# Chunked reload of the residual stream alongside the output-projection weights, with a staggered first pair of output tiles

A Trainium2 kernel in raw Bass, reviewed for correctness before it was run.

## The reference

~~~python
import math
import jax, jax.numpy as jnp
from jax import lax
import numpy as np
D_MODEL = 1024
BATCH = 1
SEQ = 512
DEPTH = 2
GRID_W = 64
CTX_LEN = 256
HEAD_DIM = 64
GQA_Q_HEADS = 8
GQA_KV_HEADS = 2
GQA_GROUP = GQA_Q_HEADS // GQA_KV_HEADS
DIFF_HEADS = 4
DIFF_V_DIM = 2 * HEAD_DIM
CONV_CH = 512
CONV_WIDTH = 31
D_FF = -(-8 * D_MODEL // (3 * 256)) * 256
Q_BLOCK = 128
ROPE_THETA = 10000.0
EPS = 1e-6
ATTN_SCALE = HEAD_DIM ** -0.5
GQA_Q_W = GQA_Q_HEADS * HEAD_DIM
GQA_KV_W = GQA_KV_HEADS * HEAD_DIM
DIFF_QK_W = DIFF_HEADS * 2 * HEAD_DIM
DIFF_V_W = DIFF_HEADS * DIFF_V_DIM
CONV_IN_W = 2 * CONV_CH
IN_WIDTHS = (GQA_Q_W, GQA_KV_W, GQA_KV_W, DIFF_QK_W, DIFF_QK_W, DIFF_V_W, CONV_IN_W)
D_IN = sum(IN_WIDTHS)
IN_OFFSETS = tuple(int(v) for v in np.cumsum(IN_WIDTHS)[:-1])
N_BRANCH = 3
kernel_name = "hybrid_gqa_diffattn_conformer_prefix_dit"
def rms_norm(x, g):
    xf = x.astype(jnp.float32)
    y = xf * lax.rsqrt(jnp.mean(xf * xf, axis=-1, keepdims=True) + EPS)
    return (y * g.astype(jnp.float32)).astype(x.dtype)
def layer_norm(x, g, b):
    xf = x.astype(jnp.float32)
    mu = jnp.mean(xf, axis=-1, keepdims=True)
    xc = xf - mu
    var = jnp.mean(xc * xc, axis=-1, keepdims=True)
    y = xc * lax.rsqrt(var + EPS) * g.astype(jnp.float32) + b.astype(jnp.float32)
    return y.astype(x.dtype)
def modulate(h, shift, scale):
    return h * (1 + scale) + shift
def axial_rope_tables(n_tokens):
    rows = n_tokens // GRID_W
    row = jnp.repeat(jnp.arange(rows, dtype=jnp.float32), GRID_W)
    col = jnp.tile(jnp.arange(GRID_W, dtype=jnp.float32), rows)
    n_freq = HEAD_DIM // 4
    inv = ROPE_THETA ** (-jnp.arange(n_freq, dtype=jnp.float32) / n_freq)
    ang = jnp.stack([row[:, None] * inv, col[:, None] * inv], axis=1)
    return jnp.cos(ang), jnp.sin(ang)
def apply_axial_rope(x, cos, sin):
    n_freq = HEAD_DIM // 4
    mid = (1,) * (x.ndim - 3)
    cb = cos.reshape((cos.shape[0],) + mid + (2, n_freq))
    sb = sin.reshape((sin.shape[0],) + mid + (2, n_freq))
    xf = x.astype(jnp.float32).reshape(x.shape[:-1] + (2, 2, n_freq))
    x1 = xf[..., 0, :]
    x2 = xf[..., 1, :]
    out = jnp.stack([x1 * cb - x2 * sb, x2 * cb + x1 * sb], axis=-2)
    return out.reshape(x.shape).astype(x.dtype)
def project_heads(p, g_q_gqa, g_k_gqa, g_q_diff, g_k_diff, rope):
    B, T, _ = p.shape
    gq, gk, gv, dq, dk, dv, cu = jnp.split(p, IN_OFFSETS, axis=-1)
    gq = rms_norm(gq.reshape(B, T, GQA_KV_HEADS, GQA_GROUP, HEAD_DIM), g_q_gqa)
    gk = rms_norm(gk.reshape(B, T, GQA_KV_HEADS, HEAD_DIM), g_k_gqa)
    gv = gv.reshape(B, T, GQA_KV_HEADS, HEAD_DIM)
    dq = rms_norm(dq.reshape(B, T, DIFF_HEADS, 2, HEAD_DIM), g_q_diff)
    dk = rms_norm(dk.reshape(B, T, DIFF_HEADS, 2, HEAD_DIM), g_k_diff)
    dv = dv.reshape(B, T, DIFF_HEADS, DIFF_V_DIM)
    if rope is not None:
        cos, sin = rope
        gq = apply_axial_rope(gq, cos, sin)
        gk = apply_axial_rope(gk, cos, sin)
        dq = apply_axial_rope(dq, cos, sin)
        dk = apply_axial_rope(dk, cos, sin)
    return gq, gk, gv, dq, dk, dv, cu
def gqa_attend(q, k, v):
    s = jnp.einsum('bqkgd,btkd->bkgqt', q * ATTN_SCALE, k).astype(jnp.float32)
    p = jax.nn.softmax(s, axis=-1).astype(v.dtype)
    return jnp.einsum('bkgqt,btkd->bqkgd', p, v)
def diff_attend(q, k, v, lam):
    s = jnp.einsum('bqhmd,bthmd->bhmqt', q * ATTN_SCALE, k).astype(jnp.float32)
    p = jax.nn.softmax(s, axis=-1)
    w = (p[:, :, 0] - lam * p[:, :, 1]).astype(v.dtype)
    return jnp.einsum('bhqt,bthe->bqhe', w, v)
def blocked_queries(fn, q):
    B, T = q.shape[:2]
    nb = T // Q_BLOCK
    qb = jnp.moveaxis(q.reshape((B, nb, Q_BLOCK) + q.shape[2:]), 1, 0)
    ob = lax.map(fn, qb)
    return jnp.moveaxis(ob, 0, 1).reshape((B, T) + ob.shape[3:])
def depthwise_conv(u, w, b):
    out = lax.conv_general_dilated(
        u, w[:, None, :].astype(u.dtype), window_strides=(1,),
        padding=[(CONV_WIDTH // 2, CONV_WIDTH // 2)],
        dimension_numbers=('NWC', 'WIO', 'NWC'),
        feature_group_count=u.shape[-1])
    return out + b
def conformer_conv(cu, w_dw, b_dw, g_ln, b_ln, w_c):
    a, g = jnp.split(cu, 2, axis=-1)
    u = a * jax.nn.sigmoid(g)
    u = depthwise_conv(u, w_dw, b_dw)
    u = jax.nn.silu(layer_norm(u, g_ln, b_ln))
    return u @ w_c
def merge_branches(h, o_gqa, o_diff, cu, lam_init, g_subln, w_a, w_b, w_dw, b_dw, g_ln, b_ln, w_c,
                   w_gate, b_gate, w_out):
    B, T, _ = h.shape
    y_a = o_gqa.reshape(B, T, GQA_Q_W) @ w_a
    o_diff = rms_norm(o_diff, g_subln) * (1.0 - lam_init)
    y_b = o_diff.reshape(B, T, DIFF_V_W) @ w_b
    y_c = conformer_conv(cu, w_dw, b_dw, g_ln, b_ln, w_c)
    gates = jax.nn.sigmoid(h @ w_gate + b_gate)
    g_a, g_b, g_c = jnp.split(gates, N_BRANCH, axis=-1)
    return (g_a * y_a + g_b * y_b + g_c * y_c) @ w_out
def swiglu(h, w_in, w_out):
    g, u = jnp.split(h @ w_in, 2, axis=-1)
    return (jax.nn.silu(g) * u) @ w_out
def setup_inputs(seed: int = 0) -> dict:
    key = jax.random.key(seed)
    ks = jax.random.split(key, 32)
    f32 = jnp.float32
    nrm = lambda k, shape, s: jax.random.normal(k, shape, f32) * s
    gain = lambda k, shape: 1.0 + 0.02 * jax.random.normal(k, shape, f32)
    L = DEPTH
    return {
        "x": nrm(ks[0], (BATCH, SEQ, D_MODEL), 1.0),
        "c": nrm(ks[1], (BATCH, D_MODEL), 1.0),
        "ctx": nrm(ks[2], (BATCH, CTX_LEN, D_MODEL), 1.0),
        "c_ctx": nrm(ks[3], (D_MODEL,), 1.0),
        "w_mod": nrm(ks[4], (L, D_MODEL, 6 * D_MODEL), 0.5 * D_MODEL ** -0.5),
        "b_mod": nrm(ks[5], (L, 6 * D_MODEL), 0.02),
        "g_norm1": gain(ks[6], (L, D_MODEL)),
        "w_in": nrm(ks[7], (L, D_MODEL, D_IN), D_MODEL ** -0.5),
        "w_gate": nrm(ks[8], (L, D_MODEL, N_BRANCH * D_MODEL), D_MODEL ** -0.5),
        "b_gate": nrm(ks[9], (L, N_BRANCH * D_MODEL), 0.02),
        "g_q_gqa": gain(ks[10], (L, HEAD_DIM)),
        "g_k_gqa": gain(ks[11], (L, HEAD_DIM)),
        "g_q_diff": gain(ks[12], (L, HEAD_DIM)),
        "g_k_diff": gain(ks[13], (L, HEAD_DIM)),
        "lambda_q1": nrm(ks[14], (L, HEAD_DIM), 0.1),
        "lambda_k1": nrm(ks[15], (L, HEAD_DIM), 0.1),
        "lambda_q2": nrm(ks[16], (L, HEAD_DIM), 0.1),
        "lambda_k2": nrm(ks[17], (L, HEAD_DIM), 0.1),
        "g_subln": gain(ks[18], (L, DIFF_V_DIM)),
        "w_dw": nrm(ks[19], (L, CONV_WIDTH, CONV_CH), CONV_WIDTH ** -0.5),
        "b_dw": nrm(ks[20], (L, CONV_CH), 0.02),
        "g_conv_ln": gain(ks[21], (L, CONV_CH)),
        "b_conv_ln": nrm(ks[22], (L, CONV_CH), 0.02),
        "w_a": nrm(ks[23], (L, GQA_Q_W, D_MODEL), GQA_Q_W ** -0.5),
        "w_b": nrm(ks[24], (L, DIFF_V_W, D_MODEL), DIFF_V_W ** -0.5),
        "w_c": nrm(ks[25], (L, CONV_CH, D_MODEL), CONV_CH ** -0.5),
        "w_out": nrm(ks[26], (L, D_MODEL, D_MODEL), D_MODEL ** -0.5),
        "g_norm2": gain(ks[27], (L, D_MODEL)),
        "w_ffn_in": nrm(ks[28], (L, D_MODEL, 2 * D_FF), D_MODEL ** -0.5),
        "w_ffn_out": nrm(ks[29], (L, D_FF, D_MODEL), D_FF ** -0.5),
    }
def reference(x, c, ctx, c_ctx, w_mod, b_mod, g_norm1, w_in, w_gate, b_gate,
              g_q_gqa, g_k_gqa, g_q_diff, g_k_diff,
              lambda_q1, lambda_k1, lambda_q2, lambda_k2, g_subln,
              w_dw, b_dw, g_conv_ln, b_conv_ln, w_a, w_b, w_c, w_out,
              g_norm2, w_ffn_in, w_ffn_out):
    n_lat = x.shape[1]
    rope = axial_rope_tables(n_lat)
    xc = ctx
    for l in range(DEPTH):
        last = l == DEPTH - 1
        lam_init = 0.8 - 0.6 * math.exp(-0.3 * l)
        lam = (jnp.exp(jnp.sum(lambda_q1[l].astype(jnp.float32) * lambda_k1[l].astype(jnp.float32)))
               - jnp.exp(jnp.sum(lambda_q2[l].astype(jnp.float32) * lambda_k2[l].astype(jnp.float32)))
               + lam_init)
        mod = jax.nn.silu(c) @ w_mod[l] + b_mod[l]
        sh1, sc1, gt1, sh2, sc2, gt2 = jnp.split(mod[:, None, :], 6, axis=-1)
        mod_c = jax.nn.silu(c_ctx) @ w_mod[l] + b_mod[l]
        csh1, csc1, cgt1, csh2, csc2, cgt2 = jnp.split(mod_c, 6, axis=-1)
        qk_gains = (g_q_gqa[l], g_k_gqa[l], g_q_diff[l], g_k_diff[l])
        branch_w = (g_subln[l], w_a[l], w_b[l], w_dw[l], b_dw[l], g_conv_ln[l], b_conv_ln[l], w_c[l],
                    w_gate[l], b_gate[l], w_out[l])
        h = modulate(rms_norm(x, g_norm1[l]), sh1, sc1)
        hc = modulate(rms_norm(xc, g_norm1[l]), csh1, csc1)
        gq, gk, gv, dq, dk, dv, cu = project_heads(h @ w_in[l], *qk_gains, rope)
        gqc, gkc, gvc, dqc, dkc, dvc, cuc = project_heads(hc @ w_in[l], *qk_gains, None)
        gk_all = jnp.concatenate([gkc, gk], axis=1)
        gv_all = jnp.concatenate([gvc, gv], axis=1)
        dk_all = jnp.concatenate([dkc, dk], axis=1)
        dv_all = jnp.concatenate([dvc, dv], axis=1)
        o_gqa = blocked_queries(lambda qb: gqa_attend(qb, gk_all, gv_all), gq)
        o_diff = blocked_queries(lambda qb: diff_attend(qb, dk_all, dv_all, lam), dq)
        y = merge_branches(h, o_gqa, o_diff, cu, lam_init, *branch_w)
        if not last:
            oc_gqa = gqa_attend(gqc, gkc, gvc)
            oc_diff = diff_attend(dqc, dkc, dvc, lam)
            yc = merge_branches(hc, oc_gqa, oc_diff, cuc, lam_init, *branch_w)
        x = x + gt1 * y
        if not last:
            xc = xc + cgt1 * yc
        x = x + gt2 * swiglu(modulate(rms_norm(x, g_norm2[l]), sh2, sc2), w_ffn_in[l], w_ffn_out[l])
        if not last:
            xc = xc + cgt2 * swiglu(modulate(rms_norm(xc, g_norm2[l]), csh2, csc2),
                                    w_ffn_in[l], w_ffn_out[l])
    return x
_drawn_inputs = setup_inputs
def setup_inputs(seed=0):
    import zlib
    import numpy as np
    out = dict(_drawn_inputs(seed))
    spreads = {}
    factors = {'g_norm1': 8.0,
     'b_gate': 8.0,
     'g_q_gqa': 8.0,
     'g_k_gqa': 8.0,
     'g_q_diff': 8.0,
     'g_k_diff': 8.0,
     'lambda_q1': 3.426,
     'lambda_k1': 4.061,
     'lambda_q2': 3.51,
     'lambda_k2': 4.711,
     'g_subln': 8.0,
     'b_dw': 8.0,
     'g_conv_ln': 8.0,
     'b_conv_ln': 8.0,
     'g_norm2': 6.657}
    for name, (base, spread) in spreads.items():
        noise = np.random.default_rng([zlib.crc32(name.encode()), seed]).standard_normal(out[name].shape)
        drawn = base * np.exp(spread * noise) if base else spread * noise
        out[name] = __import__('jax').numpy.asarray(drawn.astype(out[name].dtype))
    for name, factor in factors.items():
        out[name] = (out[name] * factor).astype(out[name].dtype)
    return out
~~~

## The kernel before

This version passed the check below.

Parts that the change does not touch are left out, as marked.

~~~python
from contextlib import ExitStack, contextmanager
import math
import numpy as np
import concourse.bass as bass
from concourse import mybir
F32 = mybir.dt.float32
F32R = mybir.dt.float32r
ALU = mybir.AluOpType
ACT = mybir.ActivationFunctionType
AX_X = mybir.AxisListType.X
P = 128
D = 1024
KC = D // P
DEPTH = 2
LAT, CTX = 512, 256
TOK = LAT + CTX
HEAD = 64
GRID_W = 64
THETA = 10000.0
EPS = 1e-6
CONV_CH, TAPS = 512, 31
CC = CONV_CH // P
PAD = TAPS // 2
TAPS4 = 8
UW = PAD + LAT + PAD + CTX + PAD + 1
D_FF = 2816
FC = D_FF // P
HEADS = 8
FILL = {
# ... lines 30 to 36 left out
IN_TILES = 26
GROUPS = [(0, 8), (8, 8), (16, 6)]
SLOTS, STAGES = 3, 2
EARLY = 4
AHEAD = [(1, 2, 3), (1, 2, 3, 4)]
LIGHT = [(0, 2), (0, 0), (0, 2), (5, 0)]
HEAD_TAPS = [{7: [(0, 0), (0, 0), (0, 0), (0, 3), (0, 6), (0, 6)]},
             {4: LIGHT, 5: LIGHT, 6: LIGHT, 7: [(0, 3), (0, 3), (0, 4), (0, 4)]}]
MERGE_TAPS = [[3] * 4 + [9] + [8] * 11, [1] * 4 + [7] * 7 + [6] * 5]
MOD_OUT = [8, 6, 0]
MOD_GROUP = 256
MOD_GROUPS = 6 * D // MOD_GROUP
MOD_FIRST = 2 * D // MOD_GROUP
SH1, SC1, GT1, SH2, SC2, GT2 = range(6)
V_C = 0
V_BMOD = V_C + KC * 2
V_G = V_BMOD + DEPTH * 6 * KC * 2
V_BGATE = V_G + DEPTH * 2 * KC * 2
V_GQK = V_BGATE + DEPTH * 24
V_GSUB = V_GQK + DEPTH * 4
V_BDW = V_GSUB + DEPTH
V_GLN = V_BDW + DEPTH * CC
V_BLN = V_GLN + DEPTH * CC
V_LAM = V_BLN + DEPTH * CC
VECS = V_LAM + DEPTH * 4 * HEAD
K_COS, K_SIN, K_ONES, K_BLOCK, K_ID = 0, LAT, 2 * LAT, 2 * LAT + P, 2 * LAT + 2 * P
CONSTS = 2 * LAT + 3 * P
# ... lines 64 to 119 left out
def build(nc, xT, vecs, consts, wdw, w_mod, w_in, w_gate, w_br, w_out, w_fi, w_fo, out):
    x_next = nc.dram_tensor("x_next", (P, KC, LAT), F32).ap()
    with ExitStack() as ctx:
        def sb(name, shape, dt):
            return ctx.enter_context(nc.sbuf_tensor(name, shape, dt))
        sems = {}
        def S(name):
            if name not in sems:
                sems[name] = ctx.enter_context(nc.semaphore("s_" + name))
            return sems[name]
        with nc.sbuf_tensor("FIRST", [P, 2 * MOD_FIRST, KC * P], F32) as FIRST:
            pass
        H = sb("H", [P, 2, KC, TOK], F32R)
        RB = sb("RB", [P, 2 * KC * TOK], F32R)
        WHI = sb("WHI", [P, SLOTS, KC * P], F32R)
        WLO = sb("WLO", [P, SLOTS, KC * P], F32R)
        STG = sb("STG", [P, STAGES, KC * P], F32)
        X = sb("X", [P, KC, TOK], F32)
        M = sb("M", [P, KC * TOK], F32)
        U = sb("U", [P, CC * UW], F32)
        G = sb("G", [P, TOK], F32)
        T = sb("T", [P, TOK], F32)
        R = sb("R", [P, TOK], F32)
        V = sb("V", [P, V_LAM], F32)
        K = sb("K", [P, CONSTS], F32)
        WDW = sb("WDW", [P, DEPTH, CC, 4 * TAPS4], F32)
        MOD = sb("MOD", [P, DEPTH, 6, KC, 2], F32)
        A = sb("A", [P, DEPTH, 2, KC, 2], F32)
        SCX = sb("SCX", [P, 4 * KC + P - 4], F32R)
        NEGLAM = sb("NEGLAM", [P, DEPTH], F32)
        GS = sb("GS", [P, DEPTH], F32)
        EC = sb("EC", [P, 4], F32)
        NM = sb("NM", [P, 4], F32)
        L = sb("L", [P, 4], F32)
        RL = sb("RL", [P, 4], F32)
        RLN = sb("RLN", [P, 2], F32)
        v4 = lambda t, o, a, b: t[:, o:o + a * b].rearrange("p (a b) -> p a b", b=b)
        cat = lambda t, k, n=TOK: v4(t, k * n, 1, n)[:, 0, :]
        QB = RB[:, 0:4 * TOK].rearrange("p (b s t) -> p b s t", b=2, s=2)
        KB = RB[:, 4 * TOK:8 * TOK].rearrange("p (b s t) -> p b s t", b=2, s=2)
        VB = RB[:, 8 * TOK:12 * TOK].rearrange("p (b s k d) -> p b s k d", b=2, s=2, k=6)
        PT = RB[:, 12 * TOK:16 * TOK].rearrange("p (s k q) -> p s k q", s=2, k=6)
        PTS = [[PT[:, s] for s in range(2)],
               [v4(RB, o * TOK, 6, 256) for o in (6, 10)]]
        BR = RB[:, :].rearrange("p (s k t) -> p s k t", s=2, k=KC)
        PAIR = RB[:, :].rearrange("p (i s t) -> p i s t", i=KC, s=2)
        HOME = [0, 3, 5, 1, 2, 4, 6, 7]
        MOD1 = MOD[:, :, :, :, :].rearrange("p l a k s -> p (l a k s)")
        MM = M[:, 0:KC * TOK].rearrange("p (k t) -> p k t", k=KC)
        PR = M[:, 0:4 * TOK].rearrange("p (n t) -> p n t", n=4)
        XG = M[:, 4 * TOK:6 * TOK].rearrange("p (n t) -> p n t", n=2)
        XS = M[:, 6 * TOK:8 * TOK].rearrange("p (n t) -> p n t", n=2)
        OSQ, ORS = T[:, 512:768], T[:, 0:512].rearrange("p (n q) -> p n q", n=2)
        MROW = [R[0:4, 64 + MOD_GROUP * i:64 + MOD_GROUP * (i + 1)] for i in range(2)]
        FROW = [G[0:2, 16 + 256 * i:16 + 256 * (i + 1)] for i in range(2)]
        first = [g for i in range(MOD_FIRST // 2) for g in (i, i + MOD_FIRST // 2)]
        LAMS = U[:, 0:VECS - V_LAM]
        SCX4 = SCX[:, 0:4 * KC].rearrange("p (k s) -> p k s", s=4)
        SC = v4(G, 0, KC, 2)
        LM = R[:, 16:32]
        COS, SIN = K[:, K_COS:K_COS + LAT], K[:, K_SIN:K_SIN + LAT]
        ONES, BLOCK, IDENT = (K[:, o:o + P] for o in (K_ONES, K_BLOCK, K_ID))
        ps = lambda n, w: ctx.enter_context(nc.psum_tensor(n, [P, w], F32))
# ... lines 183 to 250 left out
        def conv_width(l):
            return UW - TAPS if l == 0 else LAT
        def conv_halves(l):
            w = conv_width(l)
# ... lines 255 to 257 left out
        XW = UW - TAPS
        X1 = X[:, :, :].rearrange("p k t -> p (k t)")
        def XC(l, ch):
            if l:
                return X[:, 2 * ch:2 * ch + 2, LAT:TOK]
            return X1[:, ch * XW:ch * XW + conv_width(l)]
        def XC_half(l, ch, i):
            a, w = conv_halves(l)[i]
            return X[:, 2 * ch + i, LAT:TOK] if l else X1[:, ch * XW + a:ch * XW + a + w]
        def XC_piece(l, ch, o, m):
            return XC(l, ch) if l else X1[:, ch * XW + o:ch * XW + o + m]
# ... lines 269 to 278 left out
        def _(sp):
            c = Counts(banks)
            def tile(src, n):
                t = c.at("tile")
                s = t % STAGES
                for h, (a, w) in enumerate(halves(n)):
                    if t >= STAGES:
                        sp.wait_ge(S("w_split"), 2 * (t - STAGES) + h + 1)
                        if h == 0 and tile_width[t - STAGES] < tile_width[t]:
                            sp.wait_ge(S("w_split"), 2 * (t - STAGES) + 2)
                    sp.dma_start(STG[:, s, a:a + w], src[:, a:a + w]).then_inc(S(f"w_load{s}_{h}"), 16)
                c.step("tile")
            def first_groups(i):
                for n in (2 * i, 2 * i + 1):
                    sp.dma_start(FIRST[:, 2 * n:2 * n + 2, :], w_mod[first[n]].rearrange("q p d -> p q d")).then_inc(S(f"f_load{n}"), 16)
            sp.dma_start(V[:, :], vecs[:, 0:V_LAM]).then_inc(S("vecs"), 16)
            sp.dma_start(LAMS, vecs[:, V_LAM:VECS]).then_inc(S("lams"), 16)
            sp.dma_start(K[:, K_ONES:CONSTS], consts[:, K_ONES:CONSTS]).then_inc(S("consts"), 16)
            first_groups(0)
            sp.dma_start(X[:, :, :], xT).then_inc(S("x"), 16)
            for i in range(1, MOD_FIRST // 2):
                first_groups(i)
            mods = 2 * MOD_FIRST
            for l in range(DEPTH):
                for t in [0, 2, 1, 3, *range(4, 10)]:
                    tile(w_in[l, t], KC * P)
                    if l and t == 3:
                        sp.wait_ge(S("x_done"), l)
                        sp.dma_start(x_next, X[:, :, 0:LAT]).then_inc(S("saved"), 16)
                    if l == 0 and t == 2:
                        sp.dma_start(K[:, 0:K_ONES], consts[:, 0:K_ONES]).then_inc(S("angles"), 16)
                        sp.dma_start(WDW[:, :, :, 0:TAPS], wdw).then_inc(S("wdw"), 16)
                for h in range(4):
                    for t in (1, 0, 2, 3):
                        tile(w_in[l, 10 + 4 * h + t], KC * P)
                for kind, b, j in merge_order(l):
                    if kind == "mod":
                        tile(w_mod[mods // 2, b], KC * P)
                        mods += 1
                    elif kind == "gate":
                        tile(w_gate[l, j + b * KC], KC * P)
                    else:
                        tile(w_br[l, j + b * KC], CC * P)
                    if kind == "branch" and (b, j) == (2, KC - 1):
                        sp.wait_ge(S("madd"), madds(l, 2, AHEAD[l][-1]))
                        sp.wait_ge(S("c_split"), CC * (l + 1))
                        if l == 0:
                            sp.dma_start(X[:, :, :], xT).then_inc(S("x"), 16)
                        else:
                            sp.wait_ge(S("saved"), 16)
                            sp.dma_start(X[:, :, 0:LAT], x_next).then_inc(S("x"), 16)
                for j in c.repeat(sp, 4, per_out(l)):
                    for s in range(2):
                        tile(w_out[l, j * 2 + s], KC * P)
                for g, (k0, n) in enumerate(GROUPS):
                    for f in range(n):
                        for s in range(2):
                            if mod_here(l, g, f):
                                tile(w_mod[mods // 2, s], KC * P)
                                mods += 1
                            tile(w_fi[l, f * 2 + (2 * k0 + s)], KC * P)
                    for j in range(KC):
                        if mod_out(l, g, j):
                            tile(w_mod[mods // 2, j % 2], KC * P)
                            mods += 1
                        tile(w_fo[l, j][:, k0 * P:(k0 + n) * P], n * P)
            for j in range(KC):
                sp.wait_ge(S("x_out"), j + 1)
                sp.dma_start(out[:, j, :], X[:, j, 0:LAT]).then_inc(S("stored"), 16)
            sp.wait_ge(S("stored"), 16 * KC)
        @block.gpsimd
        def _(pool):
            c = Counts(banks)
            def split(n):
                t = c.at("tile")
                s, g = t % SLOTS, t % STAGES
                for h, (a, w) in enumerate(halves(n)):
                    pool.wait_ge(S("w_hi"), 2 * t + h + 1)
                    nc.gpsimd.tensor_tensor(WLO[:, s, a:a + w], STG[:, g, a:a + w], WHI[:, s, a:a + w].bitcast(F32),
                                            ALU.subtract).then_inc(S("w_split"), 1)
                c.step("tile")
            nc.gpsimd.memset(EC[:, 0:1], EPS).then_inc(S("ec"), 1)
# ... lines 361 to 387 left out
        def _(pe):
# ... lines 389 to 392 left out
            def open_acc():
# ... lines 394 to 396 left out
                opened["acc"][b] = n + 1
                pe.wait_ge(S(f"acc_free{b}"), n + 1)
                return acc[b]
            def close_acc(mm, b):
                mm.then_inc(S("acc_full"), 1)
                in_use.remove(b)
                banks["acc"].append((b, opened["acc"][b] - 1))
                c.step("acc")
            def open_aux(more=0):
                b = c.at("aux", more) % 2
                n = opened["aux"][b]
                opened["aux"][b] = n + 1
                pe.wait_ge(S(f"aux_free{b}"), n + 1)
                return aux[b]
            def close_aux(mm):
                mm.then_inc(S("aux_full"), 1)
                b = c.at("aux") % 2
                banks["aux"].append((b, opened["aux"][b] - 1))
                c.step("aux")
            def wait_free(kind, *uses):
                for u in uses:
                    b, n = banks[kind][u]
                    pe.wait_ge(S(f"{kind}_free{b}"), n + 2)
            def product(dst, lh, ll, rh, rl, first, last):
                nc.tensor.matmul(dst, lh, rh, start=first, stop=False)
                nc.tensor.matmul(dst, lh, rl, start=False, stop=False)
                return nc.tensor.matmul(dst, ll, rh, start=False, stop=last)
            def wait_half(h):
                pe.wait_ge(S("w_split"), 2 * c.at("tile") + (h + 1))
            def tile(kn, moving, rngs, ready=None, between=None, name=None, where=None, gate=False):
                s = c.at("tile") % SLOTS
                where = where or (len(rngs) - 1, kn // 2)
                for n, (a, w) in enumerate(rngs):
                    dst = open_aux() if gate else open_acc()
                    for k in range(kn):
                        if n == 0 and k in (0, kn // 2):
                            wait_half(k // (kn // 2))
                        if ready and n == 0:
                            pe.wait_ge(S(ready[0]), ready[1] + k + 1)
                        if between and (n, k) == where:
                            between()
                        mm = product(dst[:, 0:w], WHI[:, s, k * P:(k + 1) * P], WLO[:, s, k * P:(k + 1) * P],
                                     moving(0, k)[:, a:a + w], moving(1, k)[:, a:a + w], k == 0, k == kn - 1)
                    at[name, n] = c.at("aux" if gate else "acc")
                    if gate:
                        close_aux(mm)
                    else:
                        close_acc(mm, acc.index(dst))
                tile_end.append(("aux_full", c.at("aux")) if gate else ("acc_full", c.at("acc") + 1))
                c.step("tile")
            def tile_pair(rngs, others, ready, name, other, sem="h_ready"):
                t = c.at("tile")
                dsts = [open_acc() for _ in rngs]
                odsts = [open_aux(n) for n in range(len(others))]
                for k in range(KC):
                    if k in (0, KC // 2):
                        wait_half(k // (KC // 2))
                        pe.wait_ge(S("w_split"), 2 * (t + 1) + k // (KC // 2) + 1)
                    pe.wait_ge(S(sem), ready + k + 1)
                    for i, (dst, (a, w)) in enumerate([*zip(dsts, rngs), *zip(odsts, others)]):
                        s = (t + (i >= len(rngs))) % SLOTS
                        mm = product(dst[:, 0:w], WHI[:, s, k * P:(k + 1) * P], WLO[:, s, k * P:(k + 1) * P],
                                     H[:, 0, k, a:a + w], H[:, 1, k, a:a + w], k == 0, k == KC - 1)
                        if k == KC - 1 and i < len(rngs):
                            at[name, i] = c.at("acc")
                            close_acc(mm, acc.index(dst))
                        elif k == KC - 1:
                            at[other, i - len(rngs)] = c.at("aux")
                            close_aux(mm)
                tile_end.append(("acc_full", c.at("acc") + 1))
                tile_end.append(("aux_full", c.at("aux")))
                c.step("tile", 2)
            def normed(s, k):
                return H[:, s, k, :]
            def mid(s, k):
                return BR[:, s, k, :]
            def gate_tile(l, b, j, between=None, where=None):
                tile(KC, normed, ranges(l, False), between=between, where=where, name=(l, b, j, "gate"), gate=True)
            def branch_tile(l, b, j, between=None):
                tile(CC, lambda s, k: PAIR[:, HOME[4 * (b % 2) + k], s, :], ranges(l, False), name=(l, b, j, "br"),
                     ready=("bsplit", 8 * l + 4 * b) if b < 2 else ("c_split", CC * l), between=between)
            def mod_groups(l, k):
                for _ in range(k if l == 0 else 0):
                    mod_half(0)
                    mod_half(1)
            def turn_pending():
                while c.at("turn") < c.at("mod"):
                    turn_mod()
            def conv_sums(l, k):
                c.step("lsum")
                pe.wait_ge(S("lsum"), c.at("lsum"))
                for i, (a, w) in enumerate(conv_halves(l)):
                    dst = open_acc()
                    at["conv", l, k, i] = c.at("acc")
                    close_acc(nc.tensor.matmul(dst[:, 0:w], ONES, U[:, a:a + w], start=True, stop=True), acc.index(dst))
            def tile_chunks(name, rngs):
                s = c.at("tile") % SLOTS
                for n, (a, w) in enumerate(rngs):
                    dst = open_acc()
                    for k in range(KC):
                        if n == 0 and k in (0, KC // 2):
                            wait_half(k // (KC // 2))
                        mm = product(dst[:, 0:w], WHI[:, s, k * P:(k + 1) * P], WLO[:, s, k * P:(k + 1) * P],
                                     H[:, 0, k, a:a + w], H[:, 1, k, a:a + w], k == 0, k == KC - 1)
                        if k == KC - 1:
                            at[name, n] = c.at("acc")
                            close_acc(mm, acc.index(dst))
                            if n == len(rngs) - 1:
                                tile_end.append(("acc_full", c.at("acc") + 1))
                                c.step("tile")
                        yield
            def mod_half(q):
                g = c.at("mod")
                if q == 0 and g >= 2:
                    pe.wait_ge(S("mod_row"), g)
                s = c.at("tile") % SLOTS
                row = 512 * (g % 2)
                for k in range(4):
                    if k % 2 == 0:
                        wait_half(k // 2)
                    for w in (WHI, WLO):
                        mm = nc.tensor.matmul(sco[0][:, row:row + MOD_GROUP], SCX[:, 4 * (4 * q + k):4 * (4 * q + k) + P],
                                              w[:, s, k * MOD_GROUP:(k + 1) * MOD_GROUP],
                                              start=(q == k == 0 and w is WHI), stop=(q == 1 and k == 3 and w is WLO))
                mm.then_inc(S("mod_full"), 1)
                mod_halves.step("mod")
                tile_end.append(("mod_full", mod_halves.at("mod") + 1))
                c.step("tile")
                c.step("mod", q)
            def turn_mod():
                g = c.at("turn")
                c.step("turn")
                pe.wait_ge(S("mod_row"), g + 2)
                pe.wait_ge(S("mod_sum"), g + 1)
                pe.sem_inc(S("pe_turn"), 1)
                for k in range(2):
                    t = nc.tensor.transpose(sco[1][:, 4 * k:4 * k + 4], MROW[g % 2][:, k * P:(k + 1) * P], IDENT[0:4, 0:4])
                t.then_inc(S("mod_turned"), 1)
            def head_sums(p, n, name, uses, kind="acc"):
                wait_free(kind, *uses)
                for i, (a, w) in enumerate(halves(n)):
                    at[name, i] = c.at("aux")
                    close_aux(nc.tensor.matmul(open_aux()[:, 0:w], BLOCK, XS[:, p, a:a + w], start=True, stop=True))
            def turn_v(name, uses):
                wait_free("acc", *uses)
                for i in range(2):
# ... lines 543 to 545 left out
                    at[name, i] = c.at("aux")
                    close_aux(t)
            def scores(l, g, j, q, k0):
                kv = kv_buffer(j)
                u = c.at("sc")
                pe.wait_ge(S("exp"), u)
                pe.wait_ge(S("qk"), qk_count(l, j))
                for a, w, o in ([(0, LAT, 0), (LAT, CTX, LAT)] if k0 == 0 else [(LAT, CTX, 0)]):
                    for n, (x, y) in enumerate(((0, 0), (0, 1), (1, 0))):
                        for m in range(2):
# ... lines 556 to 558 left out
                            if n == 2 and (k0 or a):
                                mm.then_inc(S(f"scored{m}"), 1)
                c.step("sc")
            def turn_probs(name, slot, k0):
                c.step("pn")
                pe.wait_ge(S("pn"), c.at("pn"))
                ks = list(range(k0, 6))
                for i, part in enumerate([ks[0:3], ks[3:6]] if k0 == 0 else [ks]):
# ... lines 567 to 636 left out
            def norm(l, k, n):
                c.step("nsq", KC)
                if (l, k) == (0, 0):
                    c.step("nadd", KC)
                    pe.wait_ge(S("nadd"), c.at("nadd"))
                    norm_sums(n, T)
                    return
                c.step("nadd", KC - 2)
                pe.wait_ge(S("nadd"), c.at("nadd"))
                dsts = [open_aux(i) for i in range(2)]
                for dst, (a, w, _) in zip(dsts, norm_parts(n)):
                    nc.tensor.matmul(dst[:, 0:w], ONES, MM[:, 0, a:a + w], start=True, stop=False)
                pe.wait_ge(S("nsq"), c.at("nsq"))
                for i, (dst, (a, w, _)) in enumerate(zip(dsts, norm_parts(n))):
                    at["sums", l, k, i] = c.at("aux")
                    close_aux(nc.tensor.matmul(dst[:, 0:w], ONES, MM[:, KC - 1, a:a + w], start=False, stop=True))
            def first_rows(n):
                pe.wait_ge(S(f"f_load{n}"), 16)
                if n >= 2:
                    pe.wait_ge(S("f_row"), n - 1)
                for k in range(KC):
                    mm = nc.tensor.matmul(sco[0][0:2, 512 * (n % 2):512 * (n % 2) + MOD_GROUP], SC[:, k, :],
                                          FIRST[:, 2 * n + k // 4, k % 4 * MOD_GROUP:(k % 4 + 1) * MOD_GROUP],
                                          start=k == 0, stop=k == KC - 1)
                mm.then_inc(S("f_full"), 1)
            def first_turn(n):
                pe.wait_ge(S("f_row"), n + 1)
                if n >= 2:
                    pe.wait_ge(S("f_sum"), n - 1)
                for k in range(2):
                    t = nc.tensor.transpose(sco[1][:, 512 * (n % 2) + 2 * k:512 * (n % 2) + 2 * k + 2],
                                            FROW[n % 2][:, k * P:(k + 1) * P], IDENT[0:2, 0:2])
                t.then_inc(S("f_turned"), 1)
            pe.wait_ge(S("silu_c"), 1)
            for n in range(MOD_FIRST):
                first_rows(n)
                if n == 1:
                    pe.wait_ge(S("consts"), 16)
                if n == 3:
                    norm(0, 0, TOK)
                for m in {1: (0, 1), 3: (2, 3), 6: (4, 5), 7: (6, 7)}.get(n, ()):
                    first_turn(m)
            pe.wait_ge(S("scx"), 1)
            for l in range(DEPTH):
                if l:
                    norm(l, 0, TOK)
                wide, slim = ranges(l, True), ranges(l, False)
                n = n_tok(l)
                uses = lambda t, rngs: [at[(l, 0, t), r] for r in range(len(rngs))]
                if paired(l, 0):
                    tile_pair(wide, slim, 2 * KC * l, (l, 0, "k"), (l, 0, "q"))
                    tile(KC, normed, wide, name=(l, 0, "v"), where=(0, KC // 2),
                         between=lambda: head_sums(1, TOK, (l, 0, "ks"), uses("k", wide)))
                    head_sums(0, n, (l, 0, "qs"), uses("q", slim), "aux")
                else:
                    tile(KC, normed, wide, ready=("h_ready", 2 * KC * l), name=(l, 0, "k"))
                    tile(KC, normed, slim, name=(l, 0, "q"), between=lambda: head_sums(1, TOK, (l, 0, "ks"), uses("k", wide)))
                    tile(KC, normed, wide, name=(l, 0, "v"), between=lambda: head_sums(0, n, (l, 0, "qs"), uses("q", slim)))
                tile(KC, normed, slim, name=(l, 0, "a"), between=lambda: turn_v((l, 0, "vt"), uses("v", wide)))
# ... lines 696 to 711 left out
                    conv_sums(l, 0)
                    turn_pending()
                    at["turned", l, "root"] = c.at("turn")
                    gate_tile(l, 2, 2, between=lambda: conv_sums(l, 1), where=(1, 0))
                    mod_groups(l, 1)
                    gate_tile(l, 2, 3, between=turn_pending)
                    mod_groups(l, 1)
                else:
                    at["turned", l, "mean"] = at["turned", l, "root"] = c.at("turn")
                    gate_tile(l, 2, 1)
                    gate_tile(l, 2, 2)
                    conv_sums(l, 0)
                    gate_tile(l, 2, 3, between=lambda: conv_sums(l, 1), where=(0, 6))
                    gate_tile(l, 2, 4)
                gate_tile(l, 2, 0, between=turn_pending)
                for j in range(KC):
                    if j and j not in AHEAD[l]:
                        gate_tile(l, 2, j, between=turn_pending)
                    at["turned", l, 2, j] = c.at("turn")
                    branch_tile(l, 2, j, turn_pending)
                    half(0, j and j not in AHEAD[l])
                    half(1, j and j not in AHEAD[l])
                turn_pending()
                at["merged", l] = dict(c.n)
                tile_pair(slim, slim, KC * l, (l, "out", 0), (l, "out", 1), "msplit")
                for _ in range(2, KC):
                    tile(KC, normed, slim)
                norm(l, 1, n)
                for g, (k0, m) in enumerate(GROUPS):
                    for f in range(m):
                        if (g, f) == (0, 0):
                            tile_pair(slim, slim, 2 * KC * l + KC, (l, "up", 0), (l, "up", 1))
                            at["turned", l, "up", g, f] = c.at("turn")
                            continue
                        for s in range(2):
                            if mod_here(l, g, f):
                                mod_half(s)
                            tile(KC, normed, slim, between=turn_pending if s == 0 else None)
                        at["turned", l, "up", g, f] = c.at("turn")
                    if g == len(GROUPS) - 1:
                        turn_pending()
                    for j in range(KC):
                        if mod_out(l, g, j):
                            mod_half(j % 2)
                        tile(m, mid, slim, ready=("mid_chunks", 1 + FC * l + k0) if j % 2 == 0 else None,
                             between=turn_pending if j % 2 == 0 else None)
                        at["turned", l, "down", g, j] = c.at("turn")
        @block.scalar
        def _(act):
# ... lines 761 to 774 left out
            def hi():
                t = split.at("tile")
                if t == len(tile_width):
                    return
                s, g, n = t % SLOTS, t % STAGES, tile_width[t]
                if t >= SLOTS:
                    name, value = tile_end[t - SLOTS]
                    act.wait_ge(S(name), value)
                for h, (a, w) in enumerate(halves(n)):
                    act.wait_ge(S(f"w_load{g}_{h}"), t // STAGES * 16 + 16)
                    nc.scalar.activation(WHI[:, s, a:a + w], STG[:, g, a:a + w], ACT.Copy).then_inc(S("w_hi"), 1)
                split.step("tile")
            def fn(dst, src, f, sem=None, **kw):
# ... lines 788 to 1259 left out
        def _(dve):
# ... lines 1261 to 1272 left out
            def rope(p, uses, kind="acc"):
# ... lines 1274 to 1278 left out
                own("rope", nc.vector.stream_shuffle(G[:, 0:LAT], XG[:, p, 0:LAT], [(k + 16) % 32 for k in range(32)]))
                tt(G[:, 0:LAT], G[:, 0:LAT], SIN, ALU.mult).then_inc(S("rope"), 1)
                tt(XG[:, p, 0:LAT], XG[:, p, 0:LAT], COS, ALU.mult).then_inc(S("rope"), 1)
                c.step("rope", 2)
                dve.wait_ge(S("rope"), c.at("rope"))
                tt(XG[:, p, 0:LAT], XG[:, p, 0:LAT], G[:, 0:LAT], ALU.add).then_inc(S("rope2"), 1)
                c.step("rope2")
            def normed(p, n):
# ... lines 1287 to 1462 left out
            def gained_lo(l, k, j, n):
                pieces = norm_parts(n)
                for i, (a, w, s) in enumerate(pieces):
# ... lines 1466 to 1468 left out
                    nc.vector.scalar_tensor_tensor(H[:, 1, j, a:a + w], MM[:, j, a:a + w], sh, H[:, 0, j, a:a + w].bitcast(F32),
                                                   ALU.add, ALU.subtract).then_inc(S("h_ready" if i == len(pieces) - 1 else "h_part"), 1)
            def norm(l, k, n):
                if (l, k) != (0, 0):
# ... lines 1473 to 1483 left out
                def lo(j):
                    c.step("nhi")
                    dve.wait_ge(S("nhi"), c.at("nhi"))
                    tt(H[:, 1, j, 0:n], MM[:, j, 0:n], H[:, 0, j, 0:n].bitcast(F32), ALU.subtract).then_inc(S("h_ready"), 1)
                if (l, k) == (0, 0):
                    for j in range(KC):
# ... lines 1490 to 1508 left out
            def add_square(j, n):
                c.step("nsq")
                dve.wait_ge(S("nsq"), c.at("nsq"))
                if j:
                    own("nadd", tt(MM[:, 0, 0:n], MM[:, 0, 0:n], MM[:, j, 0:n], ALU.add))
            def residual(l, j, rngs, part, paired=False):
                for i, (a, w) in enumerate(rngs):
                    if paired:
# ... lines 1517 to 1562 left out
            for l in range(DEPTH):
# ... lines 1564 to 1604 left out
                def merged_lo(k):
                    c.step("mhi")
                    dve.wait_ge(S("mhi"), c.at("mhi"))
                    tt(H[:, 1, k, 0:n], MM[:, k, 0:n], H[:, 0, k, 0:n].bitcast(F32), ALU.subtract).then_inc(S("msplit"), 1)
                w0 = conv_width(l)
                for b in range(2):
# ... lines 1611 to 1646 left out
                mod_groups(at["turned", l, "root"])
                dve.wait_ge(S("lrs"), l + 1)
                for ch in range(CC):
                    tt(XC(l, ch), XC(l, ch), like(l, U[:, UW:UW + w0]), ALU.mult).then_inc(S("lnx"), 1)
                for ch in range(CC):
                    for s, o, m in conv_pieces(0, n):
                        c.step("chi")
                        dve.wait_ge(S("chi"), c.at("chi"))
                        last = s + m == n
                        tt(like(l, PAIR[:, HOME[ch], 1, s:s + m]), XC_piece(l, ch, o, m),
                           like(l, PAIR[:, HOME[ch], 0, s:s + m]).bitcast(F32), ALU.subtract).then_inc(S("c_split" if last else "clo"), 1)
                if l == 0:
                    dve.wait_ge(S("c_split"), CC * (l + 1))
                    nc.vector.memset(U[:, :], 0.0).then_inc(S("u_zero"), 1)
                for j in range(KC):
                    mod_groups(at["turned", l, 2, j])
                    if j == KC - 1:
                        for k in range(4):
                            merged_lo(k)
                    merge(2, j)
                mod_groups(at["merged", l]["turn"])
                for k in range(4, KC):
                    merged_lo(k)
                c.n.update((k, at["merged", l][k]) for k in ("acc", "aux"))
                dve.wait_ge(S("x"), 16 * (l + 2))
                for j in range(KC):
                    residual(l, j, slim, GT1, paired=j == 1)
                    if j:
                        add_square(j - 1, n)
                all_evacuated()
                norm(l, 1, n)
                for g, (k0, m) in enumerate(GROUPS):
                    for f in range(m):
                        mod_groups(at["turned", l, "up", g, f])
                        c.step("acc", nr(l))
                        for i, (a, w) in enumerate(slim):
                            name = "mid_chunks" if i == len(slim) - 1 else "mid_half"
                            if (g, f) == (0, 0):
                                b_, before = banks["acc"][at[(l, "up", 0), i]]
                                dve.wait_ge(S(f"acc_free{b_}"), before + 2)
                                u = at[(l, "up", 1), i]
                                b_ = banks["aux"][u][0]
                                dve.wait_ge(S("aux_full"), u + 1)
                                dve.wait_ge(S(name), c.at(name) + 1)
                                tt(T[:, a:a + w], G[:, a:a + w], aux[b_][:, 0:w], ALU.mult).then_inc(S(f"aux_free{b_}"), 1)
                            else:
                                wait_read(dve, c, "acc", nr(l))
                                b_ = wait_acc()
                                dve.wait_ge(S(name), c.at(name) + 1)
                                tt(T[:, a:a + w], G[:, a:a + w], acc[b_][:, 0:w], ALU.mult).then_inc(S(f"acc_free{b_}"), 1)
                            c.step("midh")
# ... lines 1698 to 1712 left out
def kernel(**inputs):
# ... lines 1714 to 1735 left out
    x_all = np.concatenate([a["x"][0], a["ctx"][0]], axis=0)
    xT = np.ascontiguousarray(x_all.T.reshape(KC, P, TOK).transpose(1, 0, 2))
    two = lambda v: np.repeat(v[..., None], 2, axis=-1).reshape(P, -1)
    heads2 = lambda v: np.concatenate([v, v], axis=-1)
# ... lines 1740 to 1753 left out
    wdw = np.ascontiguousarray(a["w_dw"].reshape(DEPTH, TAPS, CC, P).transpose(3, 0, 2, 1))
    row = np.repeat(np.arange(LAT // GRID_W, dtype=f32), GRID_W)
    col = np.tile(np.arange(GRID_W, dtype=f32), LAT // GRID_W)
    inv = (f32(THETA) ** (-np.arange(16, dtype=f32) / f32(16))).astype(f32)
# ... lines 1758 to 1766 left out
    ins = {k: nc.dram_tensor("in_" + k, v.shape, F32, kind="ExternalInput").ap() for k, v in arrays.items()}
    out = nc.dram_tensor("out_x", (P, KC, LAT), F32, kind="ExternalOutput").ap()
# ... lines 1769 to 1773 left out
~~~

## The change

The residual stream X, which serves as scratch during the convolution, was reloaded in one large DMA ahead of the `w_out` weights. The change cuts the reload into four pieces of two chunks each. Each piece is queued behind the two weight tiles it belongs with, so the first projection weights arrive sooner and each `residual` waits only for its own piece. `tile_pair` gains a `lag`, so the second tile of the first output pair runs three chunks behind the first and PE can start before the second weight tile is split.

~~~diff
--- before.py
+++ after.py
@@ -321,16 +321,18 @@
                         tile(w_br[l, j + b * KC], CC * P)
                     if kind == "branch" and (b, j) == (2, KC - 1):
                         sp.wait_ge(S("madd"), madds(l, 2, AHEAD[l][-1]))
                         sp.wait_ge(S("c_split"), CC * (l + 1))
-                        if l == 0:
-                            sp.dma_start(X[:, :, :], xT).then_inc(S("x"), 16)
-                        else:
+                        if l:
                             sp.wait_ge(S("saved"), 16)
-                            sp.dma_start(X[:, :, 0:LAT], x_next).then_inc(S("x"), 16)
                 for j in c.repeat(sp, 4, per_out(l)):
                     for s in range(2):
                         tile(w_out[l, j * 2 + s], KC * P)
+                    ks = slice(2 * j, 2 * j + 2)
+                    if l == 0:
+                        sp.dma_start(X[:, ks, :], xT[:, ks, :]).then_inc(S("x"), 16)
+                    else:
+                        sp.dma_start(X[:, ks, 0:LAT], x_next[:, ks, :]).then_inc(S("x"), 16)
                 for g, (k0, n) in enumerate(GROUPS):
                     for f in range(n):
                         for s in range(2):
                             if mod_here(l, g, f):
@@ -443,27 +445,30 @@
                     else:
                         close_acc(mm, acc.index(dst))
                 tile_end.append(("aux_full", c.at("aux")) if gate else ("acc_full", c.at("acc") + 1))
                 c.step("tile")
-            def tile_pair(rngs, others, ready, name, other, sem="h_ready"):
+            def tile_pair(rngs, others, ready, name, other, sem="h_ready", lag=0):
                 t = c.at("tile")
                 dsts = [open_acc() for _ in rngs]
                 odsts = [open_aux(n) for n in range(len(others))]
-                for k in range(KC):
-                    if k in (0, KC // 2):
-                        wait_half(k // (KC // 2))
-                        pe.wait_ge(S("w_split"), 2 * (t + 1) + k // (KC // 2) + 1)
-                    pe.wait_ge(S(sem), ready + k + 1)
-                    for i, (dst, (a, w)) in enumerate([*zip(dsts, rngs), *zip(odsts, others)]):
-                        s = (t + (i >= len(rngs))) % SLOTS
-                        mm = product(dst[:, 0:w], WHI[:, s, k * P:(k + 1) * P], WLO[:, s, k * P:(k + 1) * P],
-                                     H[:, 0, k, a:a + w], H[:, 1, k, a:a + w], k == 0, k == KC - 1)
-                        if k == KC - 1 and i < len(rngs):
-                            at[name, i] = c.at("acc")
-                            close_acc(mm, acc.index(dst))
-                        elif k == KC - 1:
-                            at[other, i - len(rngs)] = c.at("aux")
-                            close_aux(mm)
+                for step in range(KC + lag):
+                    for n, k in enumerate((step, step - lag)):
+                        if not 0 <= k < KC:
+                            continue
+                        if k in (0, KC // 2):
+                            pe.wait_ge(S("w_split"), 2 * (t + n) + k // (KC // 2) + 1)
+                        if n == 0:
+                            pe.wait_ge(S(sem), ready + k + 1)
+                        s = (t + n) % SLOTS
+                        for i, (dst, (a, w)) in enumerate(zip(odsts, others) if n else zip(dsts, rngs)):
+                            mm = product(dst[:, 0:w], WHI[:, s, k * P:(k + 1) * P], WLO[:, s, k * P:(k + 1) * P],
+                                         H[:, 0, k, a:a + w], H[:, 1, k, a:a + w], k == 0, k == KC - 1)
+                            if k == KC - 1 and n == 0:
+                                at[name, i] = c.at("acc")
+                                close_acc(mm, acc.index(dst))
+                            elif k == KC - 1:
+                                at[other, i] = c.at("aux")
+                                close_aux(mm)
                 tile_end.append(("acc_full", c.at("acc") + 1))
                 tile_end.append(("aux_full", c.at("aux")))
                 c.step("tile", 2)
             def normed(s, k):
@@ -732,9 +737,9 @@
                     half(0, j and j not in AHEAD[l])
                     half(1, j and j not in AHEAD[l])
                 turn_pending()
                 at["merged", l] = dict(c.n)
-                tile_pair(slim, slim, KC * l, (l, "out", 0), (l, "out", 1), "msplit")
+                tile_pair(slim, slim, KC * l, (l, "out", 0), (l, "out", 1), "msplit", 3)
                 for _ in range(2, KC):
                     tile(KC, normed, slim)
                 norm(l, 1, n)
                 for g, (k0, m) in enumerate(GROUPS):
@@ -1667,10 +1672,10 @@
                 mod_groups(at["merged", l]["turn"])
                 for k in range(4, KC):
                     merged_lo(k)
                 c.n.update((k, at["merged", l][k]) for k in ("acc", "aux"))
-                dve.wait_ge(S("x"), 16 * (l + 2))
                 for j in range(KC):
+                    dve.wait_ge(S("x"), 16 * (4 * l + j // 2 + 2))
                     residual(l, j, slim, GT1, paired=j == 1)
                     if j:
                         add_square(j - 1, n)
                 all_evacuated()
~~~

## The check

The check is the build for the chip, then a run in the instruction-level simulator with its race detector on. The run must end, and the outputs must be finite and agree with the reference within bounds. The ways it can end:

A. it passes
B. a data race: two accesses to the same memory (SBUF, PSUM or DRAM) that nothing orders, a PSUM bank conflict among them
C. a semaphore race: a wait that different increments can meet, or an increment or clear that is not ordered with a wait and can change what the wait sees
D. deadlock or hang: instructions wait on each other for ever, whether the build finds the cycle, the simulator stops, or the run times out
E. NaN or inf turns up in an output or on the way
F. wrong values: finite, but they differ from the reference by more than the check allows
G. a read of memory that was never written or still holds another tile's data, or an access out of bounds
H. the build refuses the kernel: no space, an operand or instruction that the hardware rules do not allow, or a check of the builder such as low-precision accumulation
I. the chip stops the program with an error

## The review, before the run

**Least trusted place: semaphore `x`.** SP now issues four DMAs per layer, each ending in `.then_inc(S("x"), 16)`. DVE waits for partial totals with `dve.wait_ge(S("x"), 16 * (4 * l + j // 2 + 2))`.

The totals are right. For l=0 the initial load gives 16, and the pieces bring it to 32, 48, 64 and 80, matching waits of 32 to 80. For l=1 they reach 96 to 144, and the waits are 96 to 144.

What matters is whether 32 can only mean that piece 0 has landed. The Trainium skill's DMA page says a DMA's 16 increments come from engines that finish independently. It adds that two in-flight DMAs on one semaphore can jointly satisfy a wait meant for the first, and that one queue gives no completion order. So piece 1 must not be issued until piece 0 is known to have landed.

SP never waits on `x`. Between pieces 0 and 1 it issues only W2 and W3, the third and fourth `w_out` tiles. With STAGES = 2, W3 needs `w_split` of W1, hence `w_hi` of W1. By `tile_end[t - SLOTS]` that needs PE to have finished the tile three before W1, which precedes the projection.

DVE's first `x` wait cannot sit on that chain through `residual(0)`. That residual needs W0's accumulator, which closes at step 7. At step 3 the same `tile_pair` already waits for W1's `w_split`. W1's split therefore precedes `residual(0)`, and nothing visible makes SP wait for DVE's `x` wait before piece 1.

Pieces 0 and 1 can thus be in flight together. Ten increments of piece 0 plus six of piece 1 lift `x` from 16 to 32 while part of `X[:, 0:2]` is stale. The same pattern holds for later pieces and for l=1.

Elsewhere the kernel avoids this. Weight halves use `w_load{s}_{h}`, the first groups use `f_load{n}`, and `stored` is waited on only at its full total. The old `x` had one DMA outstanding at a time.

**Between layers.** The wait for 80 precedes the later residuals, and `x_done` is waited on before the l=1 save, so piece 3 of l=0 does not mix with l=1. Safe.

**X overwritten while scratch.** The waits on `madd` and `c_split` remain ahead of all four pieces in SP order. `saved` is still awaited before `x_next` is read. Safe.

**Indices.** `slice(2 * j, 2 * j + 2)` for j = 0..3 covers the eight chunks once, and source and destination shapes agree. The body of `c.repeat` is not shown. `tile` indexes `tile_width` and forms semaphore names from its counter, which points to plain integers. Residual j touches chunk j, whose piece is j // 2.

**Deadlock.** Residual j needs a piece queued after at most W(j+1), whose load needs the split of W(j-1). PE already needs the split of Wj for that residual, so no new cycle appears.

**`tile_pair` with lag 3.** Steps 0 to 10 give each tile k = 0..7 exactly once. `2 * (t + n) + k // (KC // 2) + 1` reproduces both old split waits. The second tile reads only H chunks whose `msplit` the first tile already awaited. `start` and `stop` remain at k = 0 and k = 7 for each destination.

**PSUM and bookkeeping.** Accumulation groups stay in separately opened `acc` and `aux` banks. The `acc` closes come before the `aux` closes, and `tile_end` keeps its order. With lag 0 only the placement of the waits changes. Safe.

**Numerics and initialisation.** Each destination keeps its product order, and dtypes are unchanged. X has been written before, so an early read would return stale scratch, not unwritten memory.

The main doubt is whether the detector treats DMAs from one SP queue as completing in order. If it does, this passes.

Chances: A 0.21, B 0.08, C 0.63, D 0.02, E 0.01, F 0.02, G 0.01, H 0.02, I 0.00.

Forecast: C

## The result

The version failed with a semaphore race.

~~~text
SemaphoreRace: SP (I-484) increments semaphore 105:s_x from 32 to 48 and is not ordered after DVE (I-25978)'s wait for it >= 32, which can be met by SP (I-475) (incremented it to 32) and also by this update: on hardware the wait may pass after either.
~~~

## The repair

A later version passed the same check. Against the failing version:

~~~diff
--- before.py
+++ after.py
@@ -323,21 +323,21 @@
                         sp.wait_ge(S("madd"), madds(l, 2, AHEAD[l][-1]))
                         sp.wait_ge(S("c_split"), CC * (l + 1))
                         if l:
                             sp.wait_ge(S("saved"), 16)
                 for j in c.repeat(sp, 4, per_out(l)):
                     for s in range(2):
                         tile(w_out[l, j * 2 + s], KC * P)
                     ks = slice(2 * j, 2 * j + 2)
                     if l == 0:
-                        sp.dma_start(X[:, ks, :], xT[:, ks, :]).then_inc(S("x"), 16)
+                        sp.dma_start(X[:, ks, :], xT[:, ks, :]).then_inc(S(f"x_back{j}"), 16)
                     else:
-                        sp.dma_start(X[:, ks, 0:LAT], x_next[:, ks, :]).then_inc(S("x"), 16)
+                        sp.dma_start(X[:, ks, 0:LAT], x_next[:, ks, :]).then_inc(S(f"x_back{j}"), 16)
                 for g, (k0, n) in enumerate(GROUPS):
                     for f in range(n):
                         for s in range(2):
                             if mod_here(l, g, f):
                                 tile(w_mod[mods // 2, s], KC * P)
                                 mods += 1
                             tile(w_fi[l, f * 2 + (2 * k0 + s)], KC * P)
                     for j in range(KC):
                         if mod_out(l, g, j):
@@ -1668,19 +1668,19 @@
                     if j == KC - 1:
                         for k in range(4):
                             merged_lo(k)
                     merge(2, j)
                 mod_groups(at["merged", l]["turn"])
                 for k in range(4, KC):
                     merged_lo(k)
                 c.n.update((k, at["merged", l][k]) for k in ("acc", "aux"))
                 for j in range(KC):
-                    dve.wait_ge(S("x"), 16 * (4 * l + j // 2 + 2))
+                    dve.wait_ge(S(f"x_back{j // 2}"), 16 * (l + 1))
                     residual(l, j, slim, GT1, paired=j == 1)
                     if j:
                         add_square(j - 1, n)
                 all_evacuated()
                 norm(l, 1, n)
                 for g, (k0, m) in enumerate(GROUPS):
                     for f in range(m):
                         mod_groups(at["turned", l, "up", g, f])
                         c.step("acc", nr(l))
~~~

## Which parts matter

Each of these was run through the same check:

- only the part of the repair at lines 332 to 334 (from `sp.dma_start(X[:, ks, :], xT[:, ks, :]).then_inc(S("x"), 16)`) of the failing version: deadlocked ("DeadlockException: Deadlock detected! / simulate(): machine quiescent with 17 timeline(s) still parked — deadlock: /   core 0 I-2050: parked on SemWait { wait: SyncWait { sync_type: semaphore, id: 135, ant_name: Some("s_w_hi"), wait_mode: sem_ge_imm, wait_value: Some(205), wait_reg: None }, receive_overhead_ns: 35 }")
- only the part of the repair at lines 1677 to 1677 (from `dve.wait_ge(S("x"), 16 * (4 * l + j // 2 + 2))`) of the failing version: deadlocked ("DeadlockException: Deadlock detected! / simulate(): machine quiescent with 17 timeline(s) still parked — deadlock: /   core 0 I-2050: parked on SemWait { wait: SyncWait { sync_type: semaphore, id: 131, ant_name: Some("s_w_hi"), wait_mode: sem_ge_imm, wait_value: Some(205), wait_reg: None }, receive_overhead_ns: 35 }")

## Why

**The fault.** Each layer now queues four reload pieces on one semaphore, and DVE waits for partial totals of it. SP issues `sp.dma_start(X[:, ks, :], xT[:, ks, :]).then_inc(S("x"), 16)` for j = 0..3. DVE waits with `dve.wait_ge(S("x"), 16 * (4 * l + j // 2 + 2))`.

**The numbers in the message.** The first load of X brings `x` to 16. In layer 0, piece 0 brings it to 32 and piece 1 to 48. Those are the tool's I-475 (to 32) and I-484 (from 32 to 48). DVE's wait for 32 is the layer-0 wait before residual 0 or residual 1, because `j // 2` is 0 for both. The message does not say which of the two I-25978 is.

**Why nothing orders them.** Between the two pieces SP issues only the third and fourth `w_out` tiles. Their waits are on `w_split` of the tile two earlier (STAGES = 2), that is, of the first and second `w_out` tiles. Pool makes those increments from the split of weights, and no `x` wait on DVE stands before them in the printed code. SP never waits on `x`. So piece 1 may be in flight when DVE tests for 32, and its increments can stand in for missing ones of piece 0. The totals are correct; the attribution is not.

The old code was safe because a layer had one DMA on `x`. SP issued layer 1's reload only after `sp.wait_ge(S("c_split"), CC * (l + 1))`. That value needs layer-1 DVE work, which comes after DVE's layer-0 wait.

**The repair.** Each piece increments its own `x_back{j}`, and DVE waits `dve.wait_ge(S(f"x_back{j // 2}"), 16 * (l + 1))`. Only piece `j // 2` can now meet that wait. Each semaphore gets 16 per layer. The second 16 is ordered after the layer-0 wait by the same `c_split` wait: it needs 8, and DVE supplies only 4 per layer. This is a cure, not a silencing: no two reload pieces in flight share a semaphore.

**The parts.** Neither side works alone.

- SP side alone: `x` receives only the first load's 16. DVE, arriving later at its layer-0 wait for 32, has no increment to meet it.
- DVE side alone: DVE waits for 16 on `x_back0`, which no instruction increments, while SP goes on raising `x`.

Both runs print one of 17 parked timelines, a wait for `s_w_hi` at 205. The printed code that waits on that semaphore is Pool's `split`, where 205 is 2 * 102 + 0 + 1. Pool there waits for ACT's `hi()`. That is most likely downstream of DVE's stall; the links between are inferred.

**What has nothing to do with it.** The `lag` in `tile_pair`, the moved `w_split` waits and the chunk slices are the same in the passing version.

**Not settled.** The message names one pair only. By the printed code the waits for 48 and 64, and those for 96, 112 and 128 in layer 1, appear to have the same shape, and the repair covers them all. The wait for 80 does not, because layer 1's first piece comes after the `c_split` wait. Making SP wait for the previous piece before issuing the next would keep their increments apart on a chip; it was not run.

## On a chip

Yes in principle: the Trainium skill's DMA page says the 16 increments come from engines that finish independently, and it reports stale partitions on trn2 when two DMAs in flight shared one semaphore. Here a lagging engine could leave part of `X[:, 0:2]` holding old scratch when residual 0 or 1 reads it, giving wrong values with no error. How often the two pieces really overlap, with two weight loads between them, was not run on a chip.

## The review in hindsight

The forecast was right, and it named the semaphore, the values 16, 32 and 48, and the two pieces that the tool later reported. The deciding step was to go past the matching totals and ask "whether 32 can only mean that piece 0 has landed".

It then followed W3's load back through `w_split` of W1 and found no `x` wait of DVE on that path. The conclusion holds, but one step is too short. PE needs only the first half of W1's split before W0's accumulators close: in step 7 the first tile's products come before the wait for W1's second half, and W3's second half is loaded only after that half is split. In the printed `hi()` and `split`, though, the second half follows the first with no wait on DVE, so the path still holds no `x` wait.

The doubt it left open, whether the detector treats DMAs from one SP queue as completing in order, is answered as far as the forecast needs: coming from one SP queue did not spare the pair. The message does not show how the detector models completion order. Its clearing of `tile_pair` agrees with the repair, which leaves that function alone. The half-tile step is the one flaw found, and it does not change the forecast.

## What to carry to other kernels

When one DMA is split into several, look again at its semaphore. A wait for a partial total cannot tell which DMA has landed if the next DMA on that semaphore may be issued before the earlier one is known to have landed; matching totals and a single issuing queue do not rule that out. The message here names one order that was missing: the later increment after the wait. Use one semaphore per piece in flight, and check that its reuse on the next trip is ordered after the earlier wait. Change the increments and the waits together: either side alone deadlocked here.
